# Preparing the first FFN stage's block-product operands during phase 1, passing them through DRAM, and feeding them slot by slot at the start of phase 2

A Trainium2 kernel in Tile, reviewed for correctness before it was run.

## The reference

~~~python
import jax
import jax.numpy as jnp
from jax import lax
import numpy as np
D_MODEL = 1024
BATCH = 1
SEQ = 2048
DEPTH = 1
D_MIX = D_MODEL
GLA_HEADS = 4
GLA_VW = D_MIX // 2
GLA_KW = GLA_VW // 2
GLA_DV = GLA_VW // GLA_HEADS
GLA_DK = GLA_KW // GLA_HEADS
GLA_GATE_RANK = 16
GLA_GATE_NORM = 16.0
GLA_CHUNK = 64
RWKV_VW = D_MIX - GLA_VW
RWKV_HEAD = 64
RWKV_HEADS = RWKV_VW // RWKV_HEAD
DECAY_LORA = 64
AAA_LORA = 64
GATE_LORA = 128
MV_LORA = 32
GN_EPS = 64e-5
D_FF = 128 * ((8 * D_MODEL // 3 + 127) // 128)
CONV_W = 3
NORM_EPS = 1e-6
N_MOD = 6
GLA_COLS = 2 * GLA_KW + 2 * GLA_VW + GLA_GATE_RANK
RWKV_COLS = 3 * RWKV_VW + DECAY_LORA + AAA_LORA + GATE_LORA
IN_COLS = GLA_COLS + RWKV_COLS
kernel_name = 'hybrid_gla_rwkv7_convffn_adaln'
def rms_norm(x, g):
    xf = x.astype(jnp.float32)
    y = xf * lax.rsqrt(jnp.mean(xf * xf, axis=-1, keepdims=True) + NORM_EPS)
    return (y * g.astype(jnp.float32)).astype(x.dtype)
def modulate(x, g, shift, scale):
    return rms_norm(x, g) * (1 + scale[:, None, :]) + shift[:, None, :]
def token_shift(p):
    return jnp.pad(p, ((0, 0), (1, 0), (0, 0)))[:, :-1]
def gla_chunked(q, k, v, gk):
    B, T, H, DK = q.shape
    DV = v.shape[-1]
    NC = T // GLA_CHUNK
    def to_chunks(t):
        return t.reshape(B, NC, GLA_CHUNK, H, t.shape[-1]).transpose(1, 0, 3, 2, 4).astype(jnp.float32)
    qc, kc, vc, gc = (to_chunks(t) for t in (q, k, v, gk))
    G = jnp.cumsum(gc, axis=3)
    causal = jnp.tril(jnp.ones((GLA_CHUNK, GLA_CHUNK), dtype=bool))[:, :, None]
    def step(S, inp):
        qi, ki, vi, Gi = inp
        inter = jnp.einsum('bhid,bhde->bhie', qi * jnp.exp(Gi), S)
        rel = jnp.where(causal, Gi[:, :, :, None, :] - Gi[:, :, None, :, :], -jnp.inf)
        A = jnp.einsum('bhid,bhjd,bhijd->bhij', qi, ki, jnp.exp(rel))
        o = inter + jnp.einsum('bhij,bhje->bhie', A, vi)
        G_last = Gi[:, :, -1, :]
        S = jnp.exp(G_last)[..., None] * S + jnp.einsum(
            'bhjd,bhje->bhde', ki * jnp.exp(G_last[:, :, None, :] - Gi), vi)
        return S, o
    S0 = jnp.zeros((B, H, DK, DV), jnp.float32)
    _, o = lax.scan(step, S0, (qc, kc, vc, G))
    return o.transpose(1, 0, 3, 2, 4).reshape(B, T, H, DV)
def gla_group(p, gk_up, gk_b, norm_g):
    B, T, _ = p.shape
    q = p[..., :GLA_KW].reshape(B, T, GLA_HEADS, GLA_DK) * (GLA_DK ** -0.5)
    k = p[..., GLA_KW:2 * GLA_KW].reshape(B, T, GLA_HEADS, GLA_DK)
    v = p[..., 2 * GLA_KW:2 * GLA_KW + GLA_VW].reshape(B, T, GLA_HEADS, GLA_DV)
    g = p[..., 2 * GLA_KW + GLA_VW:2 * GLA_KW + 2 * GLA_VW]
    z = p[..., 2 * GLA_KW + 2 * GLA_VW:]
    gk = jax.nn.log_sigmoid((z @ gk_up + gk_b).astype(jnp.float32)) / GLA_GATE_NORM
    o = gla_chunked(q, k, v, gk.reshape(B, T, GLA_HEADS, GLA_DK))
    o = rms_norm(o, norm_g).reshape(B, T, GLA_VW)
    return o.astype(p.dtype) * jax.nn.silu(g)
def wkv7_scan(r, w, k, v, a, b):
    B, T, H, N = r.shape
    xs = tuple(t.transpose(1, 0, 2, 3) for t in (r, w, k, v, a, b))
    def step(S, inp):
        rt, wt, kt, vt, at, bt = inp
        sa = jnp.einsum('bhvk,bhk->bhv', S, at)
        S = S * wt[:, :, None, :] + sa[..., None] * bt[:, :, None, :] + vt[..., None] * kt[:, :, None, :]
        return S, jnp.einsum('bhvk,bhk->bhv', S, rt)
    _, y = lax.scan(step, jnp.zeros((B, H, N, N), jnp.float32), xs)
    return y.transpose(1, 0, 2, 3)
def rwkv7_group(p, mu, w_up, w0, a_up, a0, g_up, k_k, k_a, r_k, gn_g, gn_b, v_first, v_up, v0):
    B, T, _ = p.shape
    H, N = RWKV_HEADS, RWKV_HEAD
    p = p + (token_shift(p) - p) * mu
    c0 = 3 * RWKV_VW
    c1 = c0 + DECAY_LORA
    c2 = c1 + AAA_LORA
    c3 = c2 + GATE_LORA
    r = p[..., :RWKV_VW]
    k = p[..., RWKV_VW:2 * RWKV_VW]
    v = p[..., 2 * RWKV_VW:c0]
    w_log = -jax.nn.softplus(-(w0 + jnp.tanh(p[..., c0:c1]) @ w_up)) - 0.5
    decay = jnp.exp(-jnp.exp(w_log.astype(jnp.float32)))
    a = jax.nn.sigmoid(a0 + p[..., c1:c2] @ a_up)
    g = jax.nn.sigmoid(p[..., c2:c3]) @ g_up
    if v_first is None:
        v_first = v
    else:
        v = v + (v_first - v) * jax.nn.sigmoid(v0 + p[..., c3:] @ v_up)
    kk = (k * k_k).reshape(B, T, H, N).astype(jnp.float32)
    kk = kk * lax.rsqrt(jnp.maximum(jnp.sum(kk * kk, axis=-1, keepdims=True), 1e-24))
    k = k * (1 + (a - 1) * k_a)
    def heads(t):
        return t.reshape(B, T, H, N).astype(jnp.float32)
    rh, kh, vh, ah = heads(r), heads(k), heads(v), heads(a)
    y = wkv7_scan(rh, decay.reshape(B, T, H, N), kh, vh, -kk, kk * ah)
    mean = jnp.mean(y, axis=-1, keepdims=True)
    var = jnp.mean(jnp.square(y - mean), axis=-1, keepdims=True)
    y = ((y - mean) * lax.rsqrt(var + GN_EPS)).reshape(B, T, RWKV_VW) * gn_g + gn_b
    bonus = jnp.sum(rh * kh * r_k, axis=-1, keepdims=True) * vh
    y = y + bonus.reshape(B, T, RWKV_VW)
    return (y * g).astype(p.dtype), v_first
def conv_ffn(h, w_up, conv_w, conv_b, w_down):
    T = h.shape[1]
    u = h @ w_up
    up = jnp.pad(u, ((0, 0), (CONV_W - 1, 0), (0, 0)))
    u = sum(conv_w[j] * up[:, j:j + T] for j in range(CONV_W)) + conv_b
    gate, val = jnp.split(u, 2, axis=-1)
    return (jax.nn.silu(gate) * val) @ w_down
def setup_inputs(seed: int = 0) -> dict:
    key = jax.random.key(seed)
    ks = jax.random.split(key, 31)
    L, Lv, D = DEPTH, DEPTH - 1, D_MODEL
    def nrm(k, shape, scale):
        return jax.random.normal(k, shape, jnp.float32) * scale
    def unif(k, shape, lo, hi):
        return jax.random.uniform(k, shape, jnp.float32, lo, hi)
    return {
        'x': nrm(ks[0], (BATCH, SEQ, D), 1.0),
        'c': nrm(ks[1], (BATCH, D), 1.0),
        'ada_w': nrm(ks[2], (L, D, N_MOD * D), 0.5 * D ** -0.5),
        'ada_b': nrm(ks[3], (L, N_MOD * D), 0.05),
        'norm_mix_g': 1.0 + nrm(ks[4], (L, D), 0.02),
        'w_in': nrm(ks[5], (L, D, IN_COLS), D ** -0.5),
        'w_in_vres': nrm(ks[6], (Lv, D, MV_LORA), D ** -0.5),
        'gla_gk_up': nrm(ks[7], (L, GLA_GATE_RANK, GLA_KW), GLA_GATE_RANK ** -0.5),
        'gla_gk_b': nrm(ks[8], (L, GLA_KW), 0.5),
        'gla_norm_g': 1.0 + nrm(ks[9], (L, GLA_DV), 0.02),
        'rwkv_mu': unif(ks[10], (L, RWKV_COLS), 0.0, 1.0),
        'rwkv_mu_vres': unif(ks[11], (Lv, MV_LORA), 0.0, 1.0),
        'w_lora_up': nrm(ks[12], (L, DECAY_LORA, RWKV_VW), 0.1 * DECAY_LORA ** -0.5),
        'w0': unif(ks[13], (L, RWKV_VW), -6.5, -1.5),
        'a_lora_up': nrm(ks[14], (L, AAA_LORA, RWKV_VW), AAA_LORA ** -0.5),
        'a0': nrm(ks[15], (L, RWKV_VW), 0.1),
        'g_lora_up': nrm(ks[16], (L, GATE_LORA, RWKV_VW), GATE_LORA ** -0.5),
        'v_lora_up': nrm(ks[17], (Lv, MV_LORA, RWKV_VW), MV_LORA ** -0.5),
        'v0': 1.0 + nrm(ks[18], (Lv, RWKV_VW), 0.1),
        'k_k': 0.85 + nrm(ks[19], (L, RWKV_VW), 0.02),
        'k_a': 1.0 + nrm(ks[20], (L, RWKV_VW), 0.02),
        'r_k': nrm(ks[21], (L, RWKV_HEADS, RWKV_HEAD), 0.1),
        'gn_g': 1.0 + nrm(ks[22], (L, RWKV_VW), 0.02),
        'gn_b': nrm(ks[23], (L, RWKV_VW), 0.02),
        'w_out': nrm(ks[24], (L, D_MIX, D), D_MIX ** -0.5),
        'norm_ffn_g': 1.0 + nrm(ks[25], (L, D), 0.02),
        'ffn_up': nrm(ks[26], (L, D, 2 * D_FF), D ** -0.5),
        'ffn_conv_w': nrm(ks[27], (L, CONV_W, 2 * D_FF), CONV_W ** -0.5),
        'ffn_conv_b': nrm(ks[28], (L, 2 * D_FF), 0.02),
        'ffn_down': nrm(ks[29], (L, D_FF, D), D_FF ** -0.5),
        'final_g': 1.0 + nrm(ks[30], (D,), 0.02),
    }
def reference(x, c, ada_w, ada_b, norm_mix_g, w_in, w_in_vres, gla_gk_up, gla_gk_b, gla_norm_g,
              rwkv_mu, rwkv_mu_vres, w_lora_up, w0, a_lora_up, a0, g_lora_up, v_lora_up, v0,
              k_k, k_a, r_k, gn_g, gn_b, w_out, norm_ffn_g, ffn_up, ffn_conv_w, ffn_conv_b,
              ffn_down, final_g):
    v_first = None
    for l in range(DEPTH):
        mod = jax.nn.silu(c) @ ada_w[l] + ada_b[l]
        sh_m, sc_m, gt_m, sh_f, sc_f, gt_f = jnp.split(mod, N_MOD, axis=-1)
        h = modulate(x, norm_mix_g[l], sh_m, sc_m)
        if l == 0:
            w_proj, mu, v_up_l, v0_l = w_in[0], rwkv_mu[0], None, None
        else:
            w_proj = jnp.concatenate([w_in[l], w_in_vres[l - 1]], axis=1)
            mu = jnp.concatenate([rwkv_mu[l], rwkv_mu_vres[l - 1]], axis=0)
            v_up_l, v0_l = v_lora_up[l - 1], v0[l - 1]
        proj = h @ w_proj
        o_gla = gla_group(proj[..., :GLA_COLS], gla_gk_up[l], gla_gk_b[l], gla_norm_g[l])
        o_rwkv, v_first = rwkv7_group(proj[..., GLA_COLS:], mu, w_lora_up[l], w0[l], a_lora_up[l], a0[l],
                                      g_lora_up[l], k_k[l], k_a[l], r_k[l], gn_g[l], gn_b[l],
                                      v_first, v_up_l, v0_l)
        mixed = jnp.concatenate([o_gla, o_rwkv], axis=-1) @ w_out[l]
        x = x + gt_m[:, None, :] * mixed
        h = modulate(x, norm_ffn_g[l], sh_f, sc_f)
        x = x + gt_f[:, None, :] * conv_ffn(h, ffn_up[l], ffn_conv_w[l], ffn_conv_b[l], ffn_down[l])
    return rms_norm(x, final_g)
_first_inputs = setup_inputs
def setup_inputs(seed=0):
    import zlib
    import numpy as np
    out = dict(_first_inputs(seed))
    spreads = {}
    factors = {'norm_mix_g': 7.987,
     'gla_norm_g': 64.0,
     'w_lora_up': 64.0,
     'a0': 8.0,
     'k_k': 64.0,
     'k_a': 8.0,
     'gn_g': 64.0,
     'gn_b': 64.0,
     'norm_ffn_g': 64.0,
     'ffn_conv_b': 64.0,
     'final_g': 7.705,
     'gla_gk_b': 8.0,
     'w0': 8.0}
    for name, (base, spread) in spreads.items():
        noise = np.random.default_rng([zlib.crc32(name.encode()), seed]).standard_normal(out[name].shape)
        drawn = base * np.exp(spread * noise) if base else spread * noise
        out[name] = jnp.asarray(drawn.astype(out[name].dtype))
    for name, factor in factors.items():
        out[name] = (out[name] * factor).astype(out[name].dtype)
    return out
_narrow_inputs = setup_inputs
def setup_inputs(seed=0):
    out = dict(_narrow_inputs(seed))
    wider = {'gla_norm_g': 4.06,
     'w_lora_up': 7.59,
     'w0': 4.35,
     'k_k': 12.0,
     'gn_g': 12.0,
     'gn_b': 12.0,
     'final_g': 3.13}
    for name, times in wider.items():
        mean = out[name].mean()
        out[name] = (mean + times * (out[name] - mean)).astype(out[name].dtype)
    return out
_drawn_inputs = setup_inputs
def setup_inputs(seed=0):
    import zlib
    import numpy as np
    out = dict(_drawn_inputs(seed))
    spreads = {}
    factors = {'k_k': 3.138, 'gn_g': 2.936, 'gn_b': 3.199}
    for name, (base, spread) in spreads.items():
        noise = np.random.default_rng([zlib.crc32(name.encode()), seed]).standard_normal(out[name].shape)
        drawn = base * np.exp(spread * noise) if base else spread * noise
        out[name] = jnp.asarray(drawn.astype(out[name].dtype))
    for name, factor in factors.items():
        out[name] = (out[name] * factor).astype(out[name].dtype)
    return out
~~~

## The kernel before

This version passed the check below.

Parts that the change does not touch are left out, as marked.

~~~python
from contextlib import ExitStack
import numpy as np
import concourse.bass as bass
import concourse.tile as tile
from concourse import mybir
from concourse._compat import with_exitstack
F32 = mybir.dt.float32
F32R = mybir.dt.float32r
BF16 = mybir.dt.bfloat16
U32 = mybir.dt.uint32
AF = mybir.ActivationFunctionType
ALU = mybir.AluOpType
P = 128
D = 1024
KT = 8
NB = 512
CQ = 128
NC_ = 2
NH = 22
DFF = 2816
EPS = 1e-6
GN_EPS = 64e-5
DECAY = float(np.exp(-0.5))
TQ, TK, TV, TG, TZ, TR, TRK, TRV, TWA, TPG = 0, 2, 4, 8, 12, 13, 17, 21, 25, 26
NPROJ = 27
_CL = {}
# ... lines 27 to 31 left out
NCST = _off
# ... lines 33 to 69 left out
_VL = {}
# ... lines 71 to 76 left out
NVEC = _off
@with_exitstack
def hybrid_kernel(ctx, tc, x, cst, vec, c_row, ada_t, w_in, w_v, w_first, w_z, gk_up, wa_up, g_up,
                  w_out, ffn_up, ffn_down, out, T=2048):
    nc = tc.nc
    NBLK = T // NB
    V = nc.vector
    A = nc.scalar
    G = nc.gpsimd
    PE = nc.tensor
    const = ctx.enter_context(tc.tile_pool(name="const", bufs=1))
    dram = ctx.enter_context(tc.tile_pool(name="dram", bufs=1, space=bass.MemoryType.DRAM))
    ph1 = ExitStack()
    psum_s = ctx.enter_context(tc.tile_pool(name="psum_s", bufs=2, space=bass.MemoryType.PSUM))
    pools = {"psum": ph1.enter_context(tc.tile_pool(name="psum1", bufs=2, space=bass.MemoryType.PSUM)), "g": 2}
    def transpose(out, in_):
        PE.transpose(out=out, in_=in_, identity=ident)
    def gbank():
        return pools["psum"].tile([P, 512], F32, name="g_bank", tag="g", bufs=pools["g"])
    pools["norm"] = gbank
    def bank(tag):
        own = tag in ("rs", "rj")
        return (psum_s if own else pools["psum"]).tile([P, 512], F32, name=tag + "_bank", tag=tag, bufs=1 if own else 2)
    vt = const.tile([P, NVEC], F32, name="vt")
# ... lines 101 to 105 left out
    ident = const.tile([P, P], F32, name="ident")
    mhalf = const.tile([P, 8], F32, name="mhalf")
# ... lines 108 to 110 left out
    pd = [{t0: dram.tile([P, n, NB], F32, name=f"proj_{b}_{t0}") for t0, n in groups} for b in range(NBLK)]
    mixd = [dram.tile([P, 8, NB], F32, name=f"mix_{b}") for b in range(NBLK)]
    x2d = [dram.tile([P, KT, NB], F32, name=f"x2_{b}") for b in range(NBLK)]
    mod = const.tile([P, 48], F32, name="mod")
    rn2 = const.tile([P, NBLK, 4], F32, name="rn2")
    ones1 = const.tile([P, 1], F32, name="ones1")
    V.memset(ones1, 1.0)
    cl = ph1.enter_context(tc.tile_pool(name="cl", bufs=1))
    ct = cl.tile([P, c0 - P], F32, name="ct")
# ... lines 120 to 122 left out
    pools["w"] = ph1.enter_context(tc.tile_pool(name="wp1", bufs=2))
    pools["np"], pools["nst"], pools["nhl"], pools["nev"], pools["nx"] = 2, 4, 6, 3, 2
    pools["h"] = ph1.enter_context(tc.tile_pool(name="hp1", bufs=1))
# ... lines 126 to 128 left out
    class Weights:
        def __init__(self, src, split=True, cols=1024, key=None, at=0, keep=True):
# ... lines 131 to 134 left out
            for i in range((cols + step - 1) // step):
                w = min(step, cols - i * step)
                if split and (key, at + i) in kept:
                    pair = []
                    for s_, from_ in zip(("hi", "lo"), kept[key, at + i]):
                        t = pools["w"].tile([P, step], F32R, name="w_" + s_, tag="w" + s_, bufs=pools["nhl"])
# ... lines 141 to 145 left out
                t = pools["w"].tile([P, step], F32, name="w_st", tag="wst", bufs=pools["nst"])
                nc.sync.dma_start(out=t[:, 0:w], in_=src[:, i * step:i * step + w])
                self.st.append(t)
                if split:
                    hi = pools["w"].tile([P, step], F32R, name="w_hi", tag="whi", bufs=pools["nhl"])
                    lo = pools["w"].tile([P, step], F32R, name="w_lo", tag="wlo", bufs=pools["nhl"])
# ... lines 152 to 157 left out
                    if key is not None and keep:
                        to = []
                        for s_, t in (("hi", hi), ("lo", lo)):
                            d_ = dram.tile([P, step], F32, name=f"k{s_}_{len(kept)}")
# ... lines 162 to 164 left out
        def cut(self, which, a, n):
            i = a // self.step
            return which[i][:, a - i * self.step:a - i * self.step + n]
        def pair(self, a, n):
            return self.cut(self.hi, a, n), self.cut(self.lo, a, n)
    pools["mx"] = "ev"
    VAL = 'AG'
    QB, VB, ON_POOL = 1, 1, (6, 7)
    acc2 = const.tile([P, 96], F32, name="ada_acc")
# ... lines 174 to 194 left out
    def spread(np_, r, ts=range(4)):
# ... lines 196 to 198 left out
        rb = np_.tile([P, NB], F32, name="rbc", tag="ns", bufs=1)
# ... lines 200 to 202 left out
    def add_square(np_, acc, src, first, eng):
        if first:
            A.activation(out=acc, in_=src, func=AF.Square)
        else:
            sq = (pools["sq"]() if "sq" in pools else np_.tile([P, NB], F32, name="x_sq", tag="sq", bufs=1))[:, 0:src.shape[1]]
            A.activation(out=sq, in_=src, func=AF.Square)
            eng.tensor_tensor(out=acc, in0=acc, in1=sq, op=ALU.add)
    def modulate(np_, src, rb, at, ks, h):
        for k in ks:
            hi, lo = hpair()
            h.append((hi, lo))
            xk = np_.tile([P, NB], F32, name="x_k", tag="xt", bufs=pools["nx"])
# ... lines 215 to 227 left out
    ap = ph1.enter_context(tc.tile_pool(name="ap", bufs=2))
    carry = const.tile([P, 14], F32, name="carry")
    G.memset(carry, 0.0)
    omu = const.tile([P, 14], F32, name="omu")
# ... lines 232 to 236 left out
    def hpair():
        if "pair" in pools:
            return pools["pair"]()
        hi = pools["h"].tile([P, NB], F32R, name="h_hi", tag="hhi", bufs=pools["hb"])
        lo = pools["h"].tile([P, NB], F32R, name="h_lo", tag="hlo", bufs=pools["hb"])
        return hi, lo
    ahead = {}
    EXTRA = pools["hb"] - KT
    def stats_a(b):
        src = lambda k: x[k, :, b * NB:(b + 1) * NB]
        acc = ap.tile([P, NB], F32, name="x_ss", tag="ns", bufs=1)
        for k in range(KT):
            xk = ap.tile([P, NB], F32, name="x_k", tag="xt", bufs=pools["nx"])
# ... lines 250 to 252 left out
    def stats_b(b):
        r = const.tile([P, 4], F32, name=f"rn1_{b}")
# ... lines 255 to 261 left out
    def evacuate(b, t, ps):
        ev = ap.tile([P, NB], F32, name="ev", tag="ev", bufs=pools["nev"])
# ... lines 264 to 272 left out
    def values_tok(b, h, i):
# ... lines 274 to 287 left out
        for p_ in range(2):
            ev = ap.tile([P, NB], F32, name="ev", tag="ev", bufs=pools["nev"])
# ... lines 290 to 292 left out
    def stage_b(b):
        h = ahead.pop(b)[1]
        order = ([TZ] + list(range(8, TZ)) if b == 0 else list(range(8)) + [TZ] + list(range(8, TZ))) + [TWA, TPG] + [TR + i for i in range(12)]
        for i_, t in enumerate(order):
# ... lines 297 to 305 left out
            if t == TZ:
# ... lines 307 to 314 left out
                ev = ap.tile([P, NB], F32, name="ev", tag="ev", bufs=pools["nev"])
# ... lines 316 to 352 left out
    def prep_d(b):
        h = []
        for k in range(KT):
            hi, lo = hpair()
            h.append((hi, lo))
            m = ap.tile([P, NB], F32, name="mx", tag=pools["mx"], bufs=pools["nev"])
# ... lines 359 to 374 left out
    def stage_d(b, h, acc=None, pair=False, before=None, after=None):
        if acc is None:
            acc = ap.tile([P, NB], F32, name="x_ss", tag="ns", bufs=1)
        bks = None
        for ft in range(KT):
# ... lines 380 to 398 left out
            xr = ap.tile([P, NB], F32, name="xr", tag="xt", bufs=pools["nx"])
# ... lines 400 to 410 left out
    cp = ph1.enter_context(tc.tile_pool(name="cp", bufs=1))
    cg = ph1.enter_context(tc.tile_pool(name="cg", bufs=1))
    late = ("rw_sv", "rw_uv", "rw_yq", "s_tmp", "hn_rkrj", "yf0", "yf1", "p1s", "g_up_sb", "rw_vc", "rw_pg", "rw_bv", "rw_ec",
            "rw_rbk", "rw_t", "rw_bkt", "rw_mab", "rw_y16", "rw_x32", "rw_z32")
    def ctile(shape, dt, name, tag=None, bufs=1):
        tag = tag or name
        early = tag.startswith("gl_") or tag in ("wlev", "gk_up_sb", "qz", "atf", "atd0", "atd1", "sc_row")
        return (cl if tag in late else cg if early else cp).tile(shape, dt, name=name, tag=tag, bufs=bufs)
    def cst1(shape, name, src=None, dt=F32):
        t = ctile(shape, dt, name)
        if src is not None:
# ... lines 422 to 444 left out
    ss = ap.tile([P, NB], F32, name="x_ss", tag="ns", bufs=1)
# ... lines 446 to 454 left out
    r0 = const.tile([P, 4], F32, name="rn1_0")
    rstd_tok(r0, sum_tok(ss))
    rb = spread(ap, r0)
    b1 = const.tile([P, 8], F32, name="ada_b1")
# ... lines 459 to 504 left out
    for i_ in range(3):
        wtmp = ap.tile([P, 384], F32, name="wtmp", tag="ev", bufs=pools["nev"])
# ... lines 507 to 663 left out
    def rwkv_p(b, q, n):
        cs = slice(q * CQ, (q + 1) * CQ)
        K, R = qp("rw_k"), qp("rw_r")
        VV = ctile([P, 4, CQ], F32, name="rw_v", tag="rw_v", bufs=1)
# ... lines 668 to 720 left out
        T_ = ctile([P, NC_, 4, 3, 64], F32, name="rw_t", tag="rw_t", bufs=2)
# ... lines 722 to 747 left out
        md = dram.tile([2, 8, 4 * 1040], F32, name="inv_a", tag="inv_a", bufs=2)
# ... lines 749 to 777 left out
    def rwkv_i(p):
# ... lines 779 to 786 left out
        yld = dram.tile([2, 8, 4, 16, 16], F32, name="inv_y", tag="inv_y", bufs=2)
# ... lines 788 to 792 left out
    def rwkv_j(p, n):
# ... lines 794 to 802 left out
        for a_ in range(8):
            for i in range(4):
                r = slice(32 * i, 32 * i + 32)
                PE.matmul(out=pv[r, a_, :], lhsT=mv[r, a_, 32 * (i % 2):32 * (i % 2) + 32], rhs=x32[r, a_, :], start=True, stop=True)
        qm = ctile([P, 8, 32], F32, name="rw_qm", tag="rw_x32", bufs=2)
        A.copy(out=qm, in_=pv[:, 0:8])
        ps = bank("rj")
        pv = ps.rearrange("p (a t) -> p a t", t=32)
        for a_ in range(8):
            for i in range(4):
                r = slice(32 * i, 32 * i + 32)
                PE.matmul(out=pv[r, a_, :], lhsT=qm[r, a_, :], rhs=z32[r, a_, :], start=True, stop=True)
        V.copy_predicated(out=z32, mask=inv_m, data=pv[:, 0:8])
        V.transpose(out=flat(x32), in_=flat(z32))
        yf = yfs[n % 2]
        yfv = yf.rearrange("p c h t -> p (c h) t")
        for i in range(4):
            rr_ = slice(32 * i, 32 * i + 32)
            cb = (i % 2) * 32
            (A.copy if i % 2 else V.tensor_copy)(out=yfv[rr_, :, cb:cb + 32], in_=z32[rr_])
        ps = bank("rj")
        pv = ps.rearrange("p (a t) -> p a t", t=32)
        for a_ in range(8):
            for par in range(2):
                r0, r1 = par * 64, par * 64 + 32
                PE.matmul(out=pv[r1:r1 + 32, a_, :], lhsT=mv[r0:r0 + 32, a_, 32:64], rhs=x32[r0:r0 + 32, a_, :], start=True, stop=True)
        qb = ctile([P, 8, 32], F32, name="rw_qb", tag="rw_x32", bufs=2)
        for par in range(2):
            r1 = slice(par * 64 + 32, par * 64 + 64)
            (A.copy if par else V.tensor_copy)(out=qb[r1], in_=pv[r1, 0:8])
        ps = bank("rj")
        pv = ps.rearrange("p (a t) -> p a t", t=32)
        for a_ in range(8):
            for par in range(2):
                r0, r1 = par * 64, par * 64 + 32
                PE.matmul(out=pv[r0:r0 + 32, a_, :], lhsT=qb[r1:r1 + 32, a_, :], rhs=z32[r1:r1 + 32, a_, :], start=True, stop=True)
        for par in range(2):
            r0 = slice(par * 64, par * 64 + 32)
            (A.copy if par else V.tensor_copy)(out=yfv[r0, :, 32:64], in_=pv[r0, 0:8])
        p["yf"] = yf
    def values(n, c):
        vc = parts[n]["vc"][c * 64:(c + 1) * 64].rearrange("p (h r) d -> p r h d", r=2)
        if "sv" not in state:
            state["sv"] = ctile([P, 2, 4, 64], F32, name="rw_sv", tag="rw_sv", bufs=2)
            G.memset(state["sv"][0:64, 0], 0.0)
# ... lines 848 to 850 left out
        for t_, eng in ((sv, VAL[0]), (uv, VAL[1])):
            for par, r in ((0, slice(64, 128)), (1, slice(0, 64))):
                (G.tensor_copy if eng == "G" else A.copy)(out=t_[r, par], in_=vc[:, par])
        state["uv"] = uv
    def rwkv_s(n):
# ... lines 856 to 861 left out
        for c in range(NC_):
# ... lines 863 to 865 left out
            for h in range(4):
                for par in range(2):
                    PE.matmul(out=pv[par * 64:par * 64 + 64, h, :], lhsT=T_[:, c, h, par, :], rhs=sv[:, par, h, :], start=True, stop=True)
            for par in range(2):
                r = slice(par * 64, par * 64 + 64)
                A.copy(out=p1s[r, par], in_=pv[r, 0:4])
            ps = bank("rs")
            pv = ps.rearrange("p (h d) -> p h d", h=8)
            for h in range(4):
                for par in range(2):
                    PE.matmul(out=pv[par * 64:par * 64 + 64, h, :], lhsT=yf[:, c, h, :], rhs=p1s[:, par, h, :], start=True, stop=True)
            for par in range(2):
                r = slice(par * 64, par * 64 + 64)
                A.copy(out=uv[r, par], in_=pv[r, 0:4])
            fill()
            ps = bank("rs")
            pv = ps.rearrange("p (h d) -> p h d", h=8)
            for h in range(4):
                for par in range(2):
                    PE.matmul(out=pv[par * 64:par * 64 + 64, h, :], lhsT=bkts[c][:, h, par, :], rhs=uv[:, par, h, :], start=True, stop=True)
            svn = ctile([P, 2, 4, 64], F32, name="rw_sv", tag="rw_sv", bufs=2)
            for par in range(2):
                r = slice(par * 64, par * 64 + 64)
                V.tensor_tensor(out=svn[r, par], in0=pv[r, 0:4], in1=sv[r, par], op=ALU.add)
                V.tensor_tensor(out=svn[r, par], in0=svn[r, par], in1=ec[r, :, c:c + 1].broadcast_to([64, 4, 64]), op=ALU.mult)
            state["sv"] = svn
            nn, nc_ = (n, 1) if c == 0 else (n + 1, 0)
# ... lines 893 to 900 left out
            for h in range(4):
                for par in range(2):
                    r = slice(par * 64, par * 64 + 64)
                    PE.matmul(out=pv[r, h, :], lhsT=uv[:, par, h, :], rhs=rbk[:, c, par, h, :], start=False, stop=h == 3)
            A.copy(out=yq[:, :, c * 64:(c + 1) * 64], in_=pv[:, 0:4])
        if n % 4 != 3:
            rwkv_j(parts[n + 1], n + 1)
        ysq = ctile([P, 4, CQ], F32, name="rw_ysq", tag="s_tmp", bufs=1)
        A.activation(out=ysq, in_=yq, func=AF.Square)
        nx = head_norm(ysq, "rj", lambda o, i: V.tensor_scalar(out=o, in0=i, scalar1=1.0 / 64.0, scalar2=GN_EPS, op0=ALU.mult, op1=ALU.add))
        for j in range(4):
            V.scalar_tensor_tensor(out=yq[:, j], in0=yq[:, j], scalar=vcol("gn_g", j), in1=nx[:, j], op0=ALU.mult, op1=ALU.mult)
            V.scalar_tensor_tensor(out=yq[:, j], in0=yq[:, j], scalar=vcol("gn_b", j), in1=bv[:, j], op0=ALU.add, op1=ALU.add)
        A.activation(out=pg, in_=pg, func=AF.Tanh, scale=0.5)
        G.tensor_scalar(out=pg, in0=pg, scalar1=0.5, scalar2=0.5, op0=ALU.mult, op1=ALU.add)
        ps = bank("rj")
        pv = ps.rearrange("p (j t) -> p j t", j=4)
        for j in range(4):
            PE.matmul(out=pv[:, j, :], lhsT=g_up_sb[:, j * P:(j + 1) * P], rhs=pg, start=True, stop=True)
        V.tensor_tensor(out=yq, in0=pv, in1=yq, op=ALU.mult)
        nc.sync.dma_start(out=mixd[b][:, 4:8, cs], in_=yq)
        if n % 4 == 3 and n + 1 < len(units):
            rwkv_j(parts[n + 1], n + 1)
    filler[0] = stage_b(0)
    fill(100)
    rest = ada_rest()
    units = [(b, q) for b in range(NBLK) for q in range(4)]
    nu = len(units)
    parts = {}
    def spare():
        hd = {0: prep_d(0)}
        fin = None
        for b in range(NBLK - 1):
            nxt = (lambda b=b: hd.update({b + 1: prep_d(b + 1)})) if b + 1 < NBLK - 1 else None
            fin = yield from stage_d(b, hd.pop(b), pair=True, before=nxt, after=fin)
            yield
        fin()
    def boundary(n):
        if n % 4 == 0:
            if n > 0:
                fill(100)
            nb = n // 4 + 1
            if nb == NBLK:
                lag[0] = 2000
                rate[0] = 0.55
            filler[0] = stage_b(nb) if nb < NBLK else spare()
    def prepare(n):
        parts[n] = rwkv_p(*units[n], n)
        rwkv_i(parts[n])
        for _ in range(ADA_N):
            next(rest, None)
    ADA_N = 5
    boundary(0)
# ... lines 954 to 958 left out
    for n in range(nu):
        if n + 2 < nu:
            boundary(n + 2)
        rwkv_s(n)
        parts.pop(n)
        if n + 2 < nu:
            prepare(n + 2)
        for m in range(n + 2, min(n + 3, nu)):
            gla(*units[m])
    fill(100)
    ph1.close()
    HB = 2
    NX = 5
    pools["mx"] = "xt"
    pools["psum"] = ctx.enter_context(tc.tile_pool(name="psum2", bufs=6, space=bass.MemoryType.PSUM, reuse_waits="tile"))
    pools["g"] = 6
    lp = ctx.enter_context(tc.tile_pool(name="lp", bufs=1, reuse_waits="tile"))
    h2p = ctx.enter_context(tc.tile_pool(name="h2p", bufs=4, reuse_waits="tile"))
    ap = ctx.enter_context(tc.tile_pool(name="np2", bufs=2, reuse_waits="tile"))
    pools["w"] = ctx.enter_context(tc.tile_pool(name="wp2", bufs=2, reuse_waits="tile"))
    pools["np"], pools["nst"], pools["nhl"], pools["nev"], pools["nx"] = 2, 9, 4, NX, NX
    h0p = ctx.enter_context(tc.tile_pool(name="h0p", bufs=4, reuse_waits="tile"))
    h1p = ctx.enter_context(tc.tile_pool(name="h1p", bufs=4, reuse_waits="tile"))
    up = ctx.enter_context(tc.tile_pool(name="up", bufs=2, reuse_waits="tile"))
    pools["sq"] = lambda: lp.tile([P, NB], F32, name="th", tag="th", bufs=2)
    pools["ns"] = up
    ccar = lp.tile([P, 2 * NH, 2], F32, name="ccar", bufs=1)
    G.memset(ccar, 0.0)
    o_cw, _ = _VL["conv_w"]
    ncw = lp.tile([P, 3, NH], F32, name="ncw", bufs=1)
    V.tensor_scalar(out=ncw, in0=vt[:, o_cw:o_cw + 132].rearrange("p (a t) -> p a t", a=3)[:, :, NH:2 * NH], scalar1=-1.0, scalar2=None, op0=ALU.mult)
    def hc(name):
        pl = h2p if name in ("b22", "t4") else h0p if name == "t1" else h1p
        return [pl.tile([P, NB], F32R, name=f"h_{s_}", tag=f"{name}_{s_}", bufs=4) for s_ in ("hi", "lo")]
    def ubt():
        return up.tile([P, NB + 2], F32, name="ub", tag="ub", bufs=6)
    def acct():
        return ap.tile([P, NB], F32, name="acc", tag="xt", bufs=NX)
    def split(t, pair, eng):
        hi, lo = pair
        A.copy(out=hi, in_=t)
        eng.tensor_tensor(out=lo, in0=t, in1=hi.bitcast(F32), op=ALU.subtract)
    turn = [0]
    def either():
        turn[0] += 1
        return G if turn[0] % 3 == 0 else V
    def operands_a(b):
        rb = spread(up, rn2[:, b])
        hs = {"b11": [], "b21": []}
        def piece(k):
            n_ = "b11" if k < 4 else "b21"
            hi, lo = hc(n_)
            hs[n_].append((hi, lo))
            xk = ubt()[:, 0:NB]
            nc.sync.dma_start(out=xk, in_=x2d[b][:, k, :])
            V.scalar_tensor_tensor(out=xk, in0=xk, scalar=mod[:, 32 + k:33 + k], in1=rb, op0=ALU.mult, op1=ALU.mult)
            A.activation(out=hi, in_=xk, func=AF.Identity, bias=mod[:, 24 + k:25 + k])
            V.scalar_tensor_tensor(out=lo, in0=xk, scalar=mod[:, 24 + k:25 + k], in1=hi.bitcast(F32), op0=ALU.add, op1=ALU.subtract)
        return hs, [lambda k=k: piece(k) for k in range(KT)]
    def operands_b(b, hs):
        rb = spread(up, rn2[:, b])
        for n_ in ("t2", "t3", "t1", "b22", "t4"):
            hs[n_] = []
        def put(n_, t):
            pair = hc(n_)
            hs[n_].append(pair)
            split(t, pair, either())
        def whole(n_, k):
            d = ubt()[:, 0:NB]
            hi, lo = hs[n_][k]
            either().tensor_tensor(out=d, in0=hi.bitcast(F32), in1=lo.bitcast(F32), op=ALU.add)
            return d
        def piece(k):
            two = []
            for q in (k, k + 4):
                xk = ubt()[:, 0:NB]
                nc.sync.dma_start(out=xk, in_=x2d[b][:, q, :])
                V.scalar_tensor_tensor(out=xk, in0=xk, scalar=mod[:, 32 + q:33 + q], in1=rb, op0=ALU.mult, op1=ALU.mult)
                A.activation(out=xk, in_=xk, func=AF.Identity, bias=mod[:, 24 + q:25 + q])
                two.append(xk)
            b12, b22 = two
            c = ubt()[:, 0:NB]
            V.tensor_tensor(out=c, in0=b22, in1=b12, op=ALU.subtract)
            put("t3", c)
            b11 = whole("b11", k)
            V.scalar_tensor_tensor(out=c, in0=c, scalar=-1.0, in1=b11, op0=ALU.mult, op1=ALU.subtract)
            put("t2", c)
            G.tensor_tensor(out=b12, in0=b11, in1=b12, op=ALU.subtract)
            put("t1", b12)
            put("b22", b22)
            b21 = whole("b21", k)
            V.scalar_tensor_tensor(out=c, in0=c, scalar=-1.0, in1=b21, op0=ALU.mult, op1=ALU.subtract)
            put("t4", c)
        return [lambda k=k: piece(k) for k in range(4)]
    def raw(src=None, n=NB):
        t = pools["w"].tile([P, NB], F32, name="w_st", tag="wst", bufs=pools["nst"])[:, 0:n]
        if src is not None:
            nc.sync.dma_start(out=t, in_=src)
        return t
    wturn = [0]
    def parts_of(t, n=NB, down=False):
        pair = [pools["w"].tile([P, NB], F32R, name=f"w_{s_}", tag=f"w{s_}", bufs=pools["nhl"])[:, 0:n] for s_ in ("hi", "lo")]
        wturn[0] += 1
        split(t, pair, V if down or wturn[0] % 2 else G)
        return pair
    bg, idle = [], []
    def bg_step():
        if bg:
            bg.pop(0)()
        elif idle:
            idle.pop(0)()
    class Up:
        def __init__(self, j, what, u, hs, hid):
            self.j, self.what, self.u, self.hs, self.hid = j, what, u, hs, hid
        def load(self):
            u, j = self.u, self.j
            half = lambda t, c: ffn_up[t][:, c * NB:(c + 1) * NB]
            if self.what == 1:
                u["a11"], u["a21"] = raw(half(j, 0)), raw(half(NH + j, 0))
            elif self.what == 2:
                u["a12"], u["a22"] = raw(half(j, 1)), raw(half(NH + j, 1))
            elif self.what == 6:
                u["s1"], u["s2"] = raw(), raw()
                G.tensor_tensor(out=u["s1"], in0=u["a21"], in1=u["a22"], op=ALU.add)
                G.tensor_tensor(out=u["s2"], in0=u["s1"], in1=u["a11"], op=ALU.add)
                G.tensor_tensor(out=u["a21"], in0=u["a21"], in1=u["a11"], op=ALU.add)
        def prep(self):
            u = self.u
            if self.what == 3:
                G.tensor_tensor(out=u["s2"], in0=u["s2"], in1=u["a12"], op=ALU.add)
            self.w = parts_of(u[{1: "a11", 2: "a12", 3: "s2", 4: "a22", 5: "s1", 6: "s2", 7: "a21"}[self.what]])
        def mm(self):
            u, what = self.u, self.what
            bank_ = {1: "x", 2: "w", 3: "x", 4: "z", 5: "x", 6: "x", 7: "z"}[what]
            first, last = what in (1, 2, 7), what in (2, 3, 4)
            if first:
                u[bank_] = gbank()
            ps = self.ps = u[bank_]
            ops = self.hs[{1: "b11", 2: "b21", 3: "b22", 4: "t4", 5: "t1", 6: "t2", 7: "t3"}[what]]
            wh, wl = self.w
            for k in range(4):
                c = slice(k * P, (k + 1) * P)
                hi, lo = ops[k]
                PE.matmul(out=ps, lhsT=wh[:, c], rhs=hi, start=first and k == 0, stop=False, skip_group_check=True)
                PE.matmul(out=ps, lhsT=wh[:, c], rhs=lo, start=False, stop=False, skip_group_check=True)
                PE.matmul(out=ps, lhsT=wl[:, c], rhs=hi, start=False, stop=last and k == 3, skip_group_check=True)
        def post(self):
            u, j = self.u, self.j
            if self.what in (1, 3, 5, 6):
                n_ = {1: "c11", 6: "c21", 5: "c22", 3: "c12"}[self.what]
                u[n_] = ubt()
                A.copy(out=u[n_][:, 2:NB + 2], in_=self.ps)
            if self.what in (2, 4, 5):
                n_ = {2: "c11", 4: "c21", 5: "c22"}[self.what]
                o_ = u[n_][:, 2:NB + 2]
                V.tensor_tensor(out=o_, in0=u["z"] if self.what == 5 else self.ps, in1=o_, op=ALU.add)
            if self.what == 3:
                u["cg"] = [None, None]
                bg.extend(lambda i=i: conv(j, u, ("c11", "c12"), "cg", i) for i in range(2))
            if self.what == 4:
                u["cv"] = [None, None]
                bg.extend(lambda i=i: conv(NH + j, u, ("c21", "c22"), "cv", i) for i in range(2))
                bg.extend(lambda i=i: hidden(u, i, self.hid) for i in range(2))
    def conv(t, u, names, to, i):
        taps = [vt[:, o_cw + 44 * a_ + t:o_cw + 44 * a_ + t + 1] if t < NH else ncw[:, a_, t - NH:t - NH + 1] for a_ in range(3)]
        u_, u1 = u[names[i]], u[names[1]]
        if i == 0:
# ... lines 1126 to 1128 left out
        cv = lp.tile([P, NB], F32, name="cv", tag="cv", bufs=4)
        A.activation(out=cv, in_=u_[:, 2:NB + 2], func=AF.Identity, scale=taps[2], bias=vcol("conv_b", t))
        V.scalar_tensor_tensor(out=cv, in0=u_[:, 1:NB + 1], scalar=taps[1], in1=cv, op0=ALU.mult, op1=ALU.add)
        V.scalar_tensor_tensor(out=cv, in0=u_[:, 0:NB], scalar=taps[0], in1=cv, op0=ALU.mult, op1=ALU.add)
        u[to][i] = cv
    def hidden(u, i, hid):
        cg, cv = u["cg"][i], u["cv"][i]
        th = lp.tile([P, NB], F32, name="th", tag="th", bufs=2)
# ... lines 1137 to 1139 left out
        hh, hl = (lp.tile([P, NB], F32R, name="h" + s_, tag="h" + s_, bufs=4 * HB) for s_ in "hl")
        A.copy(out=hh, in_=th)
        V.tensor_tensor(out=hl, in0=th, in1=hh.bitcast(F32), op=ALU.subtract)
        hid[i].append((hh, hl))
    accd = [[dram.tile([P, NB], F32, name=f"acc_{b}_{ft}") for ft in range(KT)] for b in range(NBLK)]
    def down(ft, w, hid, a_, c=slice(0, NB)):
        n = len(hid)
        ps = gbank()[:, c]
        a_ = a_[:, c]
        for j in range(n):
            wh, wl = (w_[:, j * P:(j + 1) * P] for w_ in w)
            hh, hl = (t_[:, c] for t_ in hid[j])
            PE.matmul(out=ps, lhsT=wh, rhs=hh, start=j == 0, stop=False)
            PE.matmul(out=ps, lhsT=wh, rhs=hl, start=False, stop=False)
            PE.matmul(out=ps, lhsT=wl, rhs=hh, start=False, stop=j == n - 1)
        V.scalar_tensor_tensor(out=a_, in0=ps, scalar=mod[:, 40 + ft:41 + ft], in1=a_, op0=ALU.mult, op1=ALU.add)
    class Down:
        def __init__(self, b, i, ft, group, hid, shared, sums=None):
            self.b, self.i, self.ft, self.group, self.hid, self.shared, self.sums = b, i, ft, group, hid, shared, sums
        def load(self):
            k0, k1 = self.group
            if self.i == 0:
                self.shared["raw"] = raw(ffn_down[self.ft][:, k0 * P:k1 * P], (k1 - k0) * P)
        def prep(self):
            k0, k1 = self.group
            if self.i == 0:
                self.shared["w"] = parts_of(self.shared["raw"], (k1 - k0) * P, down=True)
            self.a_ = acct()
            nc.sync.dma_start(out=self.a_, in_=x2d[self.b][:, self.ft, :] if k0 == 0 else accd[self.b][self.ft])
        def mm(self):
            down(self.ft, self.shared["w"], self.hid[self.i], self.a_)
        def post(self):
            if self.sums is not None:
                add_square(ap, self.sums[self.i], self.a_, self.ft == 0, V)
            nc.sync.dma_start(out=accd[self.b][self.ft], in_=self.a_)
    class Other:
        def __init__(self, f):
            self.mm = f
        def load(self):
            pass
        prep = post = load
    def run(slots):
        at, ahead_ = {"load": 0, "prep": 0}, {"load": 6, "prep": 3}
        for s, slot in enumerate(slots):
            for what in ("load", "prep"):
                while at[what] < min(len(slots), s + ahead_[what] + 1):
                    getattr(slots[at[what]], what)()
                    at[what] += 1
            slot.mm()
            slot.post()
            bg_step()
    def finish_head(b, sums, ts=range(4)):
        r = lp.tile([P, 4], F32, name="rn3", tag="rn3", bufs=2)
        rstd_tok(r, sum_tok(sums, ts), ts)
        return spread(up, r, ts)
    def finish_tile(b, ft, rb, acc=None, c=slice(0, NB)):
        if acc is None:
            a_ = acct()
            nc.sync.dma_start(out=a_, in_=accd[b][ft])
        else:
            a_ = acc[ft][:, c]
        if ft % 3 == 2:
            G.tensor_tensor(out=a_, in0=a_, in1=rb[:, c], op=ALU.mult)
            A.activation(out=a_, in_=a_, func=AF.Copy, scale=vcol("final_g", ft))
        else:
            V.scalar_tensor_tensor(out=a_, in0=a_, scalar=vcol("final_g", ft), in1=rb[:, c], op0=ALU.mult, op1=ALU.mult)
        nc.sync.dma_start(out=out[ft, :, b * NB + c.start:b * NB + c.stop], in_=a_)
    def finish_later(b, sums):
        rb = []
        idle.append(lambda: rb.append(finish_head(b, sums)))
        idle.extend(lambda ft=ft: finish_tile(b, ft, rb[0]) for ft in range(KT))
    kgroups = ((0, 2), (2, 6), (6, 10), (10, 14), (14, 18), (18, 22))
    def down_slots(e, g, hid, sums=None):
        slots = []
        for ft in range(KT):
            shared = {}
            slots += [Down(e * HB + i, i, ft, g, hid, shared, sums) for i in range(HB)]
        return slots
    def stage_e(e, hs):
        bs_ = range(e * HB, (e + 1) * HB)
        hids = {g: [[], []] for g in kgroups}
        group_of = {j: g for g in kgroups for j in range(*g)}
        us = [{} for _ in range(NH)]
        slots = []
        U = lambda j, what: slots.append(Up(j, what, us[j], hs, hids[group_of[j]]))
        for j in range(NH):
            U(j, 1)
            U(j, 2)
            if j > 1 and group_of[j - 2] != group_of[j - 1]:
                slots += down_slots(e, group_of[j - 2], hids[group_of[j - 2]])
            if j > 0:
                U(j - 1, 3)
            U(j, 6)
            if j > 0:
                U(j - 1, 4)
            U(j, 7)
            U(j, 5)
        last = kgroups[-1]
        k0, k1 = last
        more = (e + 1) * HB < NBLK
        sums = [lp.tile([P, NB], F32, name="x_ss", tag="fs", bufs=HB) for _ in bs_]
        if more:
            U(NH - 1, 3)
            U(NH - 1, 4)
            nxt = {}
            def d_begin():
                places = iter(["t2"] * 4 + ["t3"] * 4)
                pools["pair"] = lambda: hc(next(places))
                nxt["d"] = stage_d(NBLK - 1, prep_d(NBLK - 1), lp.tile([P, NB], F32, name="d_ss", tag="cv", bufs=4))
            def d_step(ft):
                next(nxt["d"], None)
                if ft == 0:
                    nxt["h"], pieces = operands_a((e + 1) * HB)
                    bg.extend(pieces)
            def d_end():
                for _ in nxt["d"]:
                    pass
                bg.extend(operands_b((e + 1) * HB + 1, nxt["h"]))
            slots.append(Other(d_begin))
            slots += [Other(lambda ft=ft: d_step(ft)) for ft in range(KT)]
            slots.append(Other(d_end))
            slots += down_slots(e, last, hids[last], sums)
            run(slots)
            while bg:
                bg_step()
            for i, b in enumerate(bs_):
                finish_later(b, sums[i])
            return nxt["h"]
        U(NH - 1, 3)
        U(NH - 1, 4)
        run(slots)
        while bg:
            bg_step()
        while idle:
            bg_step()
        wplace, aplace = iter(["b11"] * 4 + ["b21"] * 4), iter(["t2"] * 4 + ["t3"] * 4)
        ws, acc = [], [[], []]
        for ft in range(KT):
            pair = hc(next(wplace))
            split(raw(ffn_down[ft][:, k0 * P:k1 * P]), pair, V)
            ws.append(pair)
            tag = next(aplace)
            for i, s_ in enumerate(("hi", "lo")):
                a_ = h1p.tile([P, NB], F32, name="acc", tag=f"{tag}_{s_}", bufs=4)
                nc.sync.dma_start(out=a_, in_=accd[bs_[i]][ft])
                acc[i].append(a_)
        for i, ts in [(i, range(4)) for i in range(HB - 1)] + [(HB - 1, range(2)), (HB - 1, range(2, 4))]:
            c = slice(ts[0] * P, (ts[-1] + 1) * P)
            for ft in range(KT):
                down(ft, ws[ft], hids[last][i], acc[i][ft], c)
                add_square(ap, sums[i][:, c], acc[i][ft][:, c], ft == 0, V)
            rb = finish_head(bs_[i], sums[i], ts)
            for ft in range(KT):
                finish_tile(bs_[i], ft, rb, acc[i], c)
    hs, pieces = operands_a(0)
    for p_ in pieces:
        p_()
    for p_ in operands_b(1, hs):
        p_()
    pools["norm"] = lambda: bank("rj")
    for e in range(NBLK // HB):
        hs = stage_e(e, hs)
def layout(inputs):
    f = lambda n: np.asarray(inputs[n])
    ca = np.ascontiguousarray
    def fm(v):
        return np.asarray(v).reshape(-1, P).T
    def col_tiles(w):
        k, n = w.shape
        return ca(w.reshape(k // P, P, n // P, P).transpose(2, 1, 0, 3).reshape(n // P, P, k))
    ada_w, ada_b = f("ada_w")[0], f("ada_b")[0]
    w_in = f("w_in")[0]
    cw = f("ffn_conv_w")[0]
    mu = f("rwkv_mu")[0]
    vec = np.zeros((P, NVEC), np.float32)
    def put(n, a):
# ... lines 1316 to 1352 left out
def kernel(**inputs):
    import concourse.bacc as bacc
    from concourse.bass_utils import run_bass_kernel_spmd
    nc = bacc.Bacc("TRN2", target_bir_lowering=False, num_devices=1, dynamic_dma_scratch_size=1024)
    arrays = layout(inputs)
    args = {n: nc.dram_tensor("in_" + n, a.shape, mybir.dt.from_np(a.dtype), kind="ExternalInput").ap() for n, a in arrays.items()}
    out = nc.dram_tensor("out_0", (KT, P, 2048), F32, kind="ExternalOutput").ap()
    with tile.TileContext(nc, schedule_with_timeline_sim=True) as tc:
        hybrid_kernel(tc, out=out, **args)
    r = run_bass_kernel_spmd(nc, [{"in_" + n: a for n, a in arrays.items()}], core_ids=[0])
    return np.ascontiguousarray(r.results[0]["out_0"].reshape(D, 2048).T).reshape(1, 2048, D)
~~~

## The change

The FFN up-projection multiplies 2x2 blocks with seven products, and its first pair of token blocks used to build all seven right-hand operands at the start of phase 2 while TensorE waited. The change computes them in fp32 during the spare steps of `stage_d` in phase 1 and stores them in the DRAM tiles `opd`. The first slots of `stage_e(0)` then load and split each operand just before its first use, in an order that gives the loads time. The last `fin()` is also given a later priority, and `t2`/`t3` move to their own pool `htp`.

~~~diff
--- before.py
+++ after.py
@@ -920,8 +920,40 @@
         V.tensor_tensor(out=yq, in0=pv, in1=yq, op=ALU.mult)
         nc.sync.dma_start(out=mixd[b][:, 4:8, cs], in_=yq)
         if n % 4 == 3 and n + 1 < len(units):
             rwkv_j(parts[n + 1], n + 1)
+    opd = {n_: [dram.tile([P, NB], F32, name=f"op_{n_}_{k}") for k in range(4)] for n_ in ("b11", "b21", "t2", "t3", "t1", "b22", "t4")}
+    op_r = []
+    def operand_rows(i):
+        if not op_r:
+            op_r.append(ctile([P, D], F32, name="op_r", tag="sc_row"))
+        ps = gbank()
+        for t in range(4):
+            PE.matmul(out=ps[:, t * P:(t + 1) * P], lhsT=rn2[:, i, t:t + 1].broadcast_to([P, P]), rhs=ident, start=True, stop=True)
+        A.copy(out=op_r[0][:, i * NB:(i + 1) * NB], in_=ps)
+    def op_tile(src):
+        t = pools["w"].tile([P, NB], F32, name="op_x", tag="wst", bufs=pools["nst"])
+        nc.sync.dma_start(out=t, in_=src)
+        return t
+    def operand_scale(b, q):
+        t = op_tile(x2d[b][:, q, :])
+        V.scalar_tensor_tensor(out=t, in0=t, scalar=mod[:, 32 + q:33 + q], in1=op_r[0][:, b * NB:(b + 1) * NB], op0=ALU.mult, op1=ALU.mult)
+        A.activation(out=t, in_=t, func=AF.Identity, bias=mod[:, 24 + q:25 + q])
+        return t
+    def operand_one(q):
+        nc.sync.dma_start(out=opd["b11" if q < 4 else "b21"][q % 4], in_=operand_scale(0, q))
+    def operand_two(k):
+        b12, b22 = operand_scale(1, k), operand_scale(1, k + 4)
+        nc.sync.dma_start(out=opd["b22"][k], in_=b22)
+        b11, b21 = op_tile(opd["b11"][k]), op_tile(opd["b21"][k])
+        G.tensor_tensor(out=b11, in0=b11, in1=b12, op=ALU.subtract)
+        nc.sync.dma_start(out=opd["t1"][k], in_=b11)
+        G.tensor_tensor(out=b12, in0=b22, in1=b12, op=ALU.subtract)
+        nc.sync.dma_start(out=opd["t3"][k], in_=b12)
+        V.scalar_tensor_tensor(out=b22, in0=b22, scalar=-1.0, in1=b11, op0=ALU.mult, op1=ALU.subtract)
+        nc.sync.dma_start(out=opd["t2"][k], in_=b22)
+        V.scalar_tensor_tensor(out=b21, in0=b12, scalar=-1.0, in1=b21, op0=ALU.mult, op1=ALU.subtract)
+        nc.sync.dma_start(out=opd["t4"][k], in_=b21)
     filler[0] = stage_b(0)
     fill(100)
     rest = ada_rest()
     units = [(b, q) for b in range(NBLK) for q in range(4)]
@@ -931,11 +963,28 @@
         hd = {0: prep_d(0)}
         fin = None
         for b in range(NBLK - 1):
             nxt = (lambda b=b: hd.update({b + 1: prep_d(b + 1)})) if b + 1 < NBLK - 1 else None
-            fin = yield from stage_d(b, hd.pop(b), pair=True, before=nxt, after=fin)
+            work = stage_d(b, hd.pop(b), pair=True, before=nxt, after=fin)
+            steps = [] if b == 0 else [lambda b=b: operand_rows(b - 1)]
+            if b == 1:
+                steps += [lambda q=q: (operand_one(q), operand_one(q + 4)) for q in range(4)]
+            elif b == 2:
+                steps += [lambda k=k: operand_two(k) for k in range(4)]
+            while True:
+                try:
+                    next(work)
+                except StopIteration as end:
+                    fin = end.value
+                    break
+                if steps:
+                    steps.pop(0)()
+                yield
             yield
+        at = tc.cur_priority
+        tc.cur_priority = at + 150
         fin()
+        tc.cur_priority = at
     def boundary(n):
         if n % 4 == 0:
             if n > 0:
                 fill(100)
@@ -977,8 +1026,9 @@
     ap = ctx.enter_context(tc.tile_pool(name="np2", bufs=2, reuse_waits="tile"))
     pools["w"] = ctx.enter_context(tc.tile_pool(name="wp2", bufs=2, reuse_waits="tile"))
     pools["np"], pools["nst"], pools["nhl"], pools["nev"], pools["nx"] = 2, 9, 4, NX, NX
     h0p = ctx.enter_context(tc.tile_pool(name="h0p", bufs=4, reuse_waits="tile"))
+    htp = ctx.enter_context(tc.tile_pool(name="htp", bufs=4, reuse_waits="tile"))
     h1p = ctx.enter_context(tc.tile_pool(name="h1p", bufs=4, reuse_waits="tile"))
     up = ctx.enter_context(tc.tile_pool(name="up", bufs=2, reuse_waits="tile"))
     pools["sq"] = lambda: lp.tile([P, NB], F32, name="th", tag="th", bufs=2)
     pools["ns"] = up
@@ -987,9 +1037,9 @@
     o_cw, _ = _VL["conv_w"]
     ncw = lp.tile([P, 3, NH], F32, name="ncw", bufs=1)
     V.tensor_scalar(out=ncw, in0=vt[:, o_cw:o_cw + 132].rearrange("p (a t) -> p a t", a=3)[:, :, NH:2 * NH], scalar1=-1.0, scalar2=None, op0=ALU.mult)
     def hc(name):
-        pl = h2p if name in ("b22", "t4") else h0p if name == "t1" else h1p
+        pl = h2p if name in ("b22", "t4") else h0p if name == "t1" else htp if name in ("t2", "t3") else h1p
         return [pl.tile([P, NB], F32R, name=f"h_{s_}", tag=f"{name}_{s_}", bufs=4) for s_ in ("hi", "lo")]
     def ubt():
         return up.tile([P, NB + 2], F32, name="ub", tag="ub", bufs=6)
     def acct():
@@ -1067,12 +1117,18 @@
             bg.pop(0)()
         elif idle:
             idle.pop(0)()
     class Up:
-        def __init__(self, j, what, u, hs, hid):
-            self.j, self.what, self.u, self.hs, self.hid = j, what, u, hs, hid
+        def __init__(self, j, what, u, hs, hid, feed=None):
+            self.j, self.what, self.u, self.hs, self.hid, self.feed = j, what, u, hs, hid, feed
         def load(self):
             u, j = self.u, self.j
+            if self.feed is not None:
+                self.tiles = []
+                for k in range(4):
+                    t = ubt()[:, 0:NB] if self.feed in ("b11", "b21") else acct()
+                    nc.sync.dma_start(out=t, in_=opd[self.feed][k])
+                    self.tiles.append(t)
             half = lambda t, c: ffn_up[t][:, c * NB:(c + 1) * NB]
             if self.what == 1:
                 u["a11"], u["a21"] = raw(half(j, 0)), raw(half(NH + j, 0))
             elif self.what == 2:
@@ -1083,8 +1139,12 @@
                 G.tensor_tensor(out=u["s2"], in0=u["s1"], in1=u["a11"], op=ALU.add)
                 G.tensor_tensor(out=u["a21"], in0=u["a21"], in1=u["a11"], op=ALU.add)
         def prep(self):
             u = self.u
+            if self.feed is not None:
+                self.hs[self.feed] = [hc(self.feed) for _ in range(4)]
+                for t, pair in zip(self.tiles, self.hs[self.feed]):
+                    split(t, pair, V)
             if self.what == 3:
                 G.tensor_tensor(out=u["s2"], in0=u["s2"], in1=u["a12"], op=ALU.add)
             self.w = parts_of(u[{1: "a11", 2: "a12", 3: "s2", 4: "a22", 5: "s1", 6: "s2", 7: "a21"}[self.what]])
         def mm(self):
@@ -1214,16 +1274,32 @@
         for ft in range(KT):
             shared = {}
             slots += [Down(e * HB + i, i, ft, g, hid, shared, sums) for i in range(HB)]
         return slots
-    def stage_e(e, hs):
+    def stage_e(e, hs=None):
+        fed = hs is None
+        if fed:
+            hs = {}
         bs_ = range(e * HB, (e + 1) * HB)
         hids = {g: [[], []] for g in kgroups}
         group_of = {j: g for g in kgroups for j in range(*g)}
         us = [{} for _ in range(NH)]
         slots = []
-        U = lambda j, what: slots.append(Up(j, what, us[j], hs, hids[group_of[j]]))
-        for j in range(NH):
+        U = lambda j, what, n_=None: slots.append(Up(j, what, us[j], hs, hids[group_of[j]], n_))
+        if fed:
+            U(0, 1, "b11")
+            U(0, 2, "b21")
+            U(1, 1)
+            U(0, 6, "t2")
+            U(1, 2)
+            U(0, 7, "t3")
+            U(0, 5, "t1")
+            U(0, 3, "b22")
+            U(1, 6)
+            U(0, 4, "t4")
+            U(1, 7)
+            U(1, 5)
+        for j in range(2 if fed else 0, NH):
             U(j, 1)
             U(j, 2)
             if j > 1 and group_of[j - 2] != group_of[j - 1]:
                 slots += down_slots(e, group_of[j - 2], hids[group_of[j - 2]])
@@ -1279,9 +1355,9 @@
             split(raw(ffn_down[ft][:, k0 * P:k1 * P]), pair, V)
             ws.append(pair)
             tag = next(aplace)
             for i, s_ in enumerate(("hi", "lo")):
-                a_ = h1p.tile([P, NB], F32, name="acc", tag=f"{tag}_{s_}", bufs=4)
+                a_ = htp.tile([P, NB], F32, name="acc", tag=f"{tag}_{s_}", bufs=4)
                 nc.sync.dma_start(out=a_, in_=accd[bs_[i]][ft])
                 acc[i].append(a_)
         for i, ts in [(i, range(4)) for i in range(HB - 1)] + [(HB - 1, range(2)), (HB - 1, range(2, 4))]:
             c = slice(ts[0] * P, (ts[-1] + 1) * P)
@@ -1290,14 +1366,10 @@
                 add_square(ap, sums[i][:, c], acc[i][ft][:, c], ft == 0, V)
             rb = finish_head(bs_[i], sums[i], ts)
             for ft in range(KT):
                 finish_tile(bs_[i], ft, rb, acc[i], c)
-    hs, pieces = operands_a(0)
-    for p_ in pieces:
-        p_()
-    for p_ in operands_b(1, hs):
-        p_()
     pools["norm"] = lambda: bank("rj")
+    hs = None
     for e in range(NBLK // HB):
         hs = stage_e(e, hs)
 def layout(inputs):
     f = lambda n: np.asarray(inputs[n])
~~~

## The check

The check is the build for the chip, then a run in the instruction-level simulator with its race detector on. The run must end, and the outputs must be finite and agree with the reference within bounds. The ways it can end:

A. it passes
B. a data race: two accesses to the same memory (SBUF, PSUM or DRAM) that nothing orders, a PSUM bank conflict among them
C. a semaphore race: a wait that different increments can meet, or an increment or clear that is not ordered with a wait and can change what the wait sees
D. deadlock or hang: instructions wait on each other for ever, whether the build finds the cycle, the simulator stops, or the run times out
E. NaN or inf turns up in an output or on the way
F. wrong values: finite, but they differ from the reference by more than the check allows
G. a read of memory that was never written or still holds another tile's data, or an access out of bounds
H. the build refuses the kernel: no space, an operand or instruction that the hardware rules do not allow, or a check of the builder such as low-precision accumulation
I. the chip stops the program with an error

## The review, before the run

**Algebra of the stored operands.** This deserves the least trust, because the formulas were rewritten with in-place reuse. Let B11, B21 be the two halves of block 0 and B12, B22 those of block 1.

The old `operands_b` kept one running tile `c`:
- `t3 = B22 - B12`.
- `t2 = -c - b11 = B12 - B22 - B11`.
- `t1 = B11 - B12`.
- `t4 = -c - b21` with `c` holding t2, so `t4 = B11 + B22 - B12 - B21`.

The new `operand_two` gives:
- `b11 = b11 - b12` is B11 - B12, correct for t1.
- `b12 = b22 - b12` is B22 - B12, correct for t3. From here `b12` holds t3.
- `b22 = -b22 - b11` is -B22 - B11 + B12, correct for t2. From here `b22` holds t2.
- `V.scalar_tensor_tensor(out=b21, in0=b12, scalar=-1.0, in1=b21, ...)` reads `b12`, which is t3. The result is B12 - B22 - B21.

The required t4 is -t2 - B21, which needs `in0=b22`. The stored value is too small by B11 + 2·B22 - 2·B12, which is as large as the operand itself.

**Where it goes.** `Up.mm` uses t4 only for `what == 4`: product a22·t4 into bank `z`, which `post` adds to `c21`. That is the value half of block 0, for all 22 `j`. `conv` and `hidden` pass it on through `down`, so every feature of the first 512 tokens changes. `norm_ffn_g` is scaled by 64, so the FFN term is large beside the residual and `rms_norm` cannot hide it. Blocks 2 and 3 still use `operands_a`/`operands_b`. Everything stays finite.

**Row scale.** `lhsT=rn2[:, i, t:t+1].broadcast_to([P, P])` with `rhs=ident` gives rn2[n] on every output row, since a matmul computes lhsT.T @ rhs (the Trainium skill, "TensorE: Matmul & The Clock Gate"). It needs `rn2[:, b-1]` written by `after=fin` before the first yield of `stage_d(b)`. Those lines are not shown, so a small risk remains. The FFN columns of `mod` must also be finished by then. At least 12 `prepare` calls, 60 steps of `rest`, precede `spare`.

**Step count.** Each of b=1 and b=2 has five steps, and leftovers are not drained. `d_step` advances the unpaired form eight times, so at least five yields are likely here too.

**DRAM ordering.** `opd` and `x2d` are Tile tiles, so store-to-load dependencies are tracked. `x2d[0]` is complete before b=1, and `x2d[1]` before b=2.

**Phase-1 slots.** `operand_two` holds b12, b22, b11 and b21 at once: four `wst` tiles in four slots. Earlier `w_st` tiles are released by work that does not depend on it, so there is no cycle. `op_r` takes the `sc_row` slot after its last reader; `rest` does not wait on `op_r`.

**Phase-2 slots.**
- `ub` has 6 slots and the first two feeds need 8; `split` of b11 frees them.
- `xt` has 5 slots and t2, t3, t1, b22, t4 come in order; each is freed by its own split.
- `wst` has 9. The tenth tile, `a22` of j=1, needs only `a11` of j=0, which prep 0 and load 3 release.
- Six `g` banks cover x, w, z of j=0 and j=1.

**Product order.** For j=0 it is 1, 2, 6, 7, 5, 3, 4; j=1 gets 3 and 4 from the j=2 trip. `c22` reads `z` before product 4 enters it. Safe.

**Space.** `htp` only takes tags out of `h1p`, and the final `acc` tiles follow to `htp`. Safe.

**Priority change.** `at + 150` affects the order of ready work only; dependencies on `rn2[:, 2]` stay.

**Races.** All new accesses go through Tile tiles, with no hand-made semaphore. The row banks come from `gbank()`.

Chances: A 2%, B 1%, C 1%, D 4%, E 3%, F 85%, G 2%, H 1%, I 1%.

Forecast: F

## The result

The version gave wrong values.

~~~text
output 0 (1, 2048, 1024): relative error 5.330e-01 (under 2e-2 is asked for); farthest at (0, 332, 403): -48.75051498413086 for 37.188995361328125
~~~

## The repair

A later version passed the same check. Against the failing version:

~~~diff
--- before.py
+++ after.py
@@ -945,19 +945,19 @@
         b12, b22 = operand_scale(1, k), operand_scale(1, k + 4)
         nc.sync.dma_start(out=opd["b22"][k], in_=b22)
         b11, b21 = op_tile(opd["b11"][k]), op_tile(opd["b21"][k])
         G.tensor_tensor(out=b11, in0=b11, in1=b12, op=ALU.subtract)
         nc.sync.dma_start(out=opd["t1"][k], in_=b11)
         G.tensor_tensor(out=b12, in0=b22, in1=b12, op=ALU.subtract)
         nc.sync.dma_start(out=opd["t3"][k], in_=b12)
         V.scalar_tensor_tensor(out=b22, in0=b22, scalar=-1.0, in1=b11, op0=ALU.mult, op1=ALU.subtract)
         nc.sync.dma_start(out=opd["t2"][k], in_=b22)
-        V.scalar_tensor_tensor(out=b21, in0=b12, scalar=-1.0, in1=b21, op0=ALU.mult, op1=ALU.subtract)
+        V.scalar_tensor_tensor(out=b21, in0=b22, scalar=-1.0, in1=b21, op0=ALU.mult, op1=ALU.subtract)
         nc.sync.dma_start(out=opd["t4"][k], in_=b21)
     filler[0] = stage_b(0)
     fill(100)
     rest = ada_rest()
     units = [(b, q) for b in range(NBLK) for q in range(4)]
     nu = len(units)
     parts = {}
     def spare():
         hd = {0: prep_d(0)}
~~~

## Why

**The fault.** `operand_two` reuses its tiles in place, and one later line reads the wrong one. Write B11 and B21 for the two halves of block 0, and B12 and B22 for those of block 1. The contents change as follows:

- After the first `G.tensor_tensor`, `b11` holds B11 - B12. This is t1.
- After `G.tensor_tensor(out=b12, in0=b22, in1=b12, op=ALU.subtract)`, `b12` holds B22 - B12. This is t3.
- After the first `V.scalar_tensor_tensor`, `b22` holds -B22 - (B11 - B12) = B12 - B22 - B11. This is t2.
- `V.scalar_tensor_tensor(out=b21, in0=b12, scalar=-1.0, in1=b21, ...)` then gives -t3 - B21 = B12 - B22 - B21, and this is stored as t4.

The old `operands_b` computed t4 from `c` after `c` had become t2. That gives -t2 - B21 = B11 + B22 - B12 - B21.

**The consequence in the product.** `Up` shows which value is required. With the weights as loaded, the value half of block 0 is

c21 = a11·B11 + (a11+a21+a22)·t2 + (a11+a21)·t3 + a22·t4.

With the right t4, the a11 terms cancel, a21 keeps -B11 and a22 keeps -B21. So c21 = -(a21·B11 + a22·B21), and the negated taps in `ncw` restore the sign.

With the stored t4, the a22 factor becomes -(B21 + B11 + 2·B22 - 2·B12). Block 0 thus gets its own other half and twice the difference of two block-1 halves mixed into it. That is an error of the size of the operands, not a rounding error.

**How it reaches the message.** `hs["t4"]` is fed once, in `U(0, 4, "t4")`, and every later `what == 4` product of `stage_e(0)` reuses it. All 22 value tiles of block 0 are therefore wrong. `hidden` and `down` carry them to every output feature of tokens 0 to 511. The farthest element, (0, 332, 403), lies in that range, and -48.75 against 37.19 is finite. Every tile involved is written before it is read and Tile orders the accesses, so the NaN fill, the slot checks and the race detector have nothing to report.

**The repair.** One operand changes, `in0=b12` to `in0=b22`, so the line computes -t2 - B21. This cures the arithmetic rather than silencing the check. At that point `b22` already holds t2, and the store of t2 only reads the tile.

Nothing else differs between the failing version and the one that passed. The row scale, the `opd` round trip, the slot order of the fed products, the `htp` pool, the changed priority and the step count therefore have nothing to do with the failure.

**Not settled.** The message names only the farthest element. No run shows that tokens from 512 on were right in the failing version. The convolution may carry the last two columns of block 0 into the start of block 1, and the lines that would do so are left out. How the 5.330e-01 is formed is not shown either.

## On a chip

A chip would give wrong output for the same tokens with no error, because an ordinary Vector instruction is given the wrong but valid tile and no timing or ordering is involved. This rests on the code alone; no run on a chip is shown.

## The review in hindsight

The review named the line, the cause and the letter, and the one-operand repair confirms all three.

The deciding step was to write down what each tile held after every in-place write: "From here `b12` holds t3" and "From here `b22` holds t2". Beside it stood the old formula for t4, "`t4 = -c - b21` with `c` holding t2". With those two lists the operand `b12` could not be right. The difference it gave, B11 + 2·B22 - 2·B12, agrees with the arithmetic of the full product.

It also followed t4 to its single use, `what == 4`, and through `c21` to the first 512 tokens. The reported token 332 fits that range. The passing run with everything else unchanged bears out the points it closed as safe, slots, DRAM order and product order among them, and settles the `rn2` and `mod` values it left with a small doubt.

## What to carry to other kernels

When a running temporary is replaced by in-place reuse of several tiles, list what each name holds after every write, and compare each result symbolically with the old formula. A name such as `b12` may no longer hold what it says by the time a later line reads it. In a block product scheme, also expand every output block and see that the foreign terms cancel. The race detector and the checks on unwritten memory cannot see a wrong but valid operand.
